# A change to a kernel

A Trainium2 kernel in raw Bass for eight cores. Each change is traced through the code before it is run; then its result is given, and at the end why.

## The inputs

From the reference program:

~~~python
D_MODEL = 1024
BATCH = 1
SEQ = 512
DEPTH = 1
MEM_LEN = 256
MLA_HEADS = 8
MLA_Q_RANK = 256
MLA_KV_RANK = 128
MLA_NOPE = 64
MLA_ROPE = 32
MLA_V = 64
ROPE_THETA = 10000.0
SB_HEADS = 8
SB_HEAD_DIM = 64
X_HEADS = 4
X_HEAD_DIM = 128
D_FF = -(-8 * D_MODEL // (3 * 256)) * 256
Q_BLOCK = 128
EPS = 1e-6
SB_WIDTH = SB_HEADS * SB_HEAD_DIM
IN_SPLITS = (MLA_Q_RANK, MLA_KV_RANK, MLA_ROPE, SB_WIDTH, SB_WIDTH, SB_WIDTH, D_MODEL, D_MODEL)
D_IN = MLA_Q_RANK + MLA_KV_RANK + MLA_ROPE + 3 * SB_WIDTH + 2 * D_MODEL
kernel_name = "hybrid_mla_stickbreaking_gated_block"
_drawn_inputs = setup_inputs
def setup_inputs(seed: int = 0) -> dict:
    key = jax.random.key(seed)
    ks = jax.random.split(key, 24)
    def w(k, shape, fan_in):
        return jax.random.normal(k, shape, jnp.float32) * (fan_in ** -0.5)
    def gain(k, shape):
        return 1.0 + 0.01 * jax.random.normal(k, shape, jnp.float32)
    L = DEPTH
    return {
        "x": jax.random.normal(ks[0], (BATCH, SEQ, D_MODEL), jnp.float32),
        "mem": jax.random.normal(ks[1], (BATCH, MEM_LEN, D_MODEL), jnp.float32),
        "positions": jnp.broadcast_to(jnp.arange(SEQ, dtype=jnp.int32)[None, :], (BATCH, SEQ)),
        "g_mix": gain(ks[2], (L, D_MODEL)),
        "w_in": w(ks[3], (L, D_MODEL, D_IN), D_MODEL),
        "b_gate": 0.01 * jax.random.normal(ks[4], (L, 2, D_MODEL), jnp.float32),
        "g_q_lat": gain(ks[5], (L, MLA_Q_RANK)),
        "w_uq": w(ks[6], (L, MLA_Q_RANK, MLA_HEADS * (MLA_NOPE + MLA_ROPE)), MLA_Q_RANK),
        "g_kv_lat": gain(ks[7], (L, MLA_KV_RANK)),
        "w_ukv": w(ks[8], (L, MLA_KV_RANK, MLA_HEADS * (MLA_NOPE + MLA_V)), MLA_KV_RANK),
        "w_a_proj": w(ks[9], (L, MLA_HEADS * MLA_V, D_MODEL), MLA_HEADS * MLA_V),
        "w_b_proj": w(ks[10], (L, SB_WIDTH, D_MODEL), SB_WIDTH),
        "w_o": w(ks[11], (L, D_MODEL, D_MODEL), D_MODEL),
        "g_x": gain(ks[12], (L, D_MODEL)),
        "g_mem": gain(ks[13], (L, D_MODEL)),
        "w_xq": w(ks[14], (L, D_MODEL, X_HEADS * X_HEAD_DIM), D_MODEL),
        "w_xkv": w(ks[15], (L, D_MODEL, 2 * X_HEADS * X_HEAD_DIM), D_MODEL),
        "w_xo": w(ks[16], (L, X_HEADS * X_HEAD_DIM, D_MODEL), X_HEADS * X_HEAD_DIM),
        "g_ffn": gain(ks[17], (L, D_MODEL)),
        "w_gate": w(ks[18], (L, D_MODEL, D_FF), D_MODEL),
        "w_up": w(ks[19], (L, D_MODEL, D_FF), D_MODEL),
        "w_down": w(ks[20], (L, D_FF, D_MODEL), D_FF),
        "g_final": gain(ks[21], (D_MODEL,)),
    }
def setup_inputs(seed=0):
    import zlib
    import numpy as np
    out = dict(_drawn_inputs(seed))
    spreads = {}
    factors = {'g_mix': 8.0,
     'b_gate': 8.0,
     'g_q_lat': 8.0,
     'g_kv_lat': 8.0,
     'g_x': 8.0,
     'g_mem': 8.0,
     'g_ffn': 8.0,
     'g_final': 5.482}
    for name, (base, spread) in spreads.items():
        noise = np.random.default_rng([zlib.crc32(name.encode()), seed]).standard_normal(out[name].shape)
        drawn = base * np.exp(spread * noise) if base else spread * noise
        out[name] = __import__('jax').numpy.asarray(drawn.astype(out[name].dtype))
    for name, factor in factors.items():
        out[name] = (out[name] * factor).astype(out[name].dtype)
    return out
~~~

## The kernel

This version passes the check below. Parts that the changes do not touch are left out, as marked.

~~~python
from contextlib import ExitStack
import concourse.bass as bass
import numpy as np
from concourse import mybir
from concourse.alu_op_type import AluOpType as ALU
F32 = mybir.dt.float32
F32R = mybir.dt.float32r
I32 = mybir.dt.int32
ACT = mybir.ActivationFunctionType
AX_X = mybir.AxisListType.X
CORES = 8
P = 128
S = 512
OWN = S // CORES
D = 1024
KD = D // P
NT = S // P
MEM = 256
NH, NOPE, ROPE, DV = 8, 64, 32, 64
QK = NOPE + ROPE
QR, KVR = 256, 128
# ... lines 22 to 29 left out
MLA_SCALE = QK ** -0.5
# ... lines 31 to 34 left out
KB = 1024
C_CQ, C_CKV, C_SBQ = 0, QR, QR + KVR + ROPE
C_SBK, C_SBV = C_SBQ + 512, C_SBQ + 1024
C_G = C_SBV + 512
VC = (KVR + ROPE + 512) // 2
VREST = VC - KVR - ROPE
# ... lines 41 to 62 stand in the diff
SLOT += [CYCLE[n % len(CYCLE)] for n in range(U_END - len(SLOT))]
TURN = [SLOT[:u + 1].count(SLOT[u]) for u in range(U_END)]
def build(nc, x, xo, mem, small, ukv, stream, out):
    with ExitStack() as ctx:
        arena0 = 16512
        at = [arena0]
        def sb_at(name, shape, dt, off):
            size = int(np.prod(shape[1:])) * 4
            assert off + size <= 229344, (name, off, size)
            return nc.alloc_sbuf_tensor_at(name, shape, dt, offset=off)
        def sb(name, shape, dt=F32):
            off = at[0]
            at[0] += (int(np.prod(shape[1:])) * 4 + 31) // 32 * 32
            return sb_at(name, shape, dt, off)
        def region(size):
            off = at[0]
# ... lines 79 to 89 left out
        eps_c, half_pi_c, one_c = consts[:, 0:1], consts[:, 1:2], consts[:, 2:3]
        rs_own, rs_q, rs_x, rs_xs, rs_f = (sb(n, [P, 1]) for n in ("rs_own", "rs_q", "rs_x", "rs_xs", "rs_f"))
# ... lines 92 to 104 left out
        h_own = sb("h_own", [P, KD, OWN])
# ... lines 106 to 108 left out
        sig = sb("sig", [P, 16, OWN])
# ... lines 110 to 115 left out
        dve_row = [sb(f"dve_row{n}", [P, S]) for n in range(3)]
# ... lines 117 to 119 left out
        c0 = at[0]
        mask_mla = sb("mask_mla", [P, S])
        c_raw = sb("c_raw", [P, NT, KVR + ROPE])
        kr_tmp, kr_one, kr = sb("kr_tmp", [P, NT, ROPE]), sb("kr_one", [P, NT, ROPE]), sb("kr", [P, NT, PAIRS, ROPE])
        cn_t, kr_t, q_abs = (sb(n, [P, S]) for n in ("cn_t", "kr_t", "q_abs"))
        q_rope = sb("q_rope", [P, 2, OWN])
        q_diag = sb("q_diag", [P, PAIRS, P])
        at[0] = max(at[0], c0 + 16 * KB)
        mask_sb = sb("mask_sb", [P, NT, OWN])
        cn = sb("cn", [P, NT, KVR])
        sbq_diag = sb("sbq_diag", [P, PAIRS, P])
        w_kv = sb("w_kv", [P, 1024])
        c1 = at[0]
        a0 = region(32 * KB)
        x_t, h_lo = sb_at("x_t", [P, KD, S], F32, a0), sb_at("h_lo", [P, KD, S], F32R, a0)
        h_hi = sb_at("h_hi", [P, KD, S], F32R, a0 + 16 * KB)
        probs, p_t, stick, sp = (sb_at(n, [P, NT, S], F32, a0 + 8 * KB * i) for i, n in enumerate(("probs", "p_t", "stick", "sp")))
        sp_after = [sb_at(f"sp_after{n}", [P, S], F32, a0 + 8 * KB + 2 * KB * n) for n in range(2)]
        sp_lo = sb_at("sp_lo", [P, NT, S], F32R, a0 + 24 * KB)
        after_lo = [sb_at(f"after_lo{n}", [P, S], F32R, a0 + 8 * KB + 2 * KB * n) for n in range(2)]
        o_lat = sb_at("o_lat", [P, S], F32, a0 + 12 * KB)
        xk, xv = sb_at("xk", [P, XH, MEM], F32, a0), sb_at("xv", [P, 2, S], F32, a0 + 4 * KB)
        b0 = region(16 * KB)
# ... lines 143 to 149 stand in the diff
        mem_t, mem_lo = sb_at("mem_t", [P, KD, MEM], F32, at[0]), sb("mem_lo", [P, KD, MEM], F32R)
        rs_mem = sb("rs_mem", [P, MEM])
        xq_t = sb_at("xq_t", [P, XH, OWN], F32, at[0])
        mem_sq = sb("mem_sq", [P, MEM])
        xout_t = sb_at("xout_t", [P, XH, OWN], F32, at[0])
        mem_sum = sb("mem_sum", [P, MEM])
        w_raw, w_lo = [], []
        for s in range(RING):
            off = region(8 * KB)
            w_raw.append(sb_at(f"w_raw{s}", [P, 2048], F32, off))
            w_lo.append(sb_at(f"w_lo{s}", [P, 2048], F32R, off))
        assert c1 - c0 >= 24 * KB
        spare = [slot_x, slot_m, slot_h, c0, c0 + 8 * KB, c0 + 16 * KB, b0, a0 + 8 * KB, a0 + 16 * KB, a0 + 24 * KB, b0 + 8 * KB]
# ... lines 163 to 165 left out
        ps = [ctx.enter_context(nc.psum_tensor(f"ps{b}", [P, S], F32)) for b in range(8)]
# ... lines 167 to 172 left out
        dve_step, act_step = sem("dve_step"), sem("act_step")
        unit_done, stat_mm, rs_ok = sem("unit_done"), sem("stat_mm"), sem("rs_ok")
# ... lines 175 to 181 left out
        kt_mm, cn_t_ok, kr_t_ok, sbk_mm, sbk_ok, q_abs_mm, q_abs_ok = map(
            sem, ("kt_mm", "cn_t_ok", "kr_t_ok", "sbk_mm", "sbk_ok", "q_abs_mm", "q_abs_ok"))
        sbq_row_ok, sbq_mm, sbq_ok = map(sem, ("sbq_row_ok", "sbq_mm", "sbq_ok"))
        s_mm, s_min_ok, e_ok, p_ok, p_t_mm, pt_act_ok, pt_dve_ok = map(
            sem, ("s_mm", "s_min_ok", "e_ok", "p_ok", "p_t_mm", "pt_act_ok", "pt_dve_ok"))
        o_lat_mm, o_lat_ok, uv_mm, oa_ok = map(sem, ("o_lat_mm", "o_lat_ok", "uv_mm", "oa_ok"))
        g_row_ok, g_mm, g_bias_ok, g_exp_ok, sig_ok = map(sem, ("g_row_ok", "g_mm", "g_bias_ok", "g_exp_ok", "sig_ok"))
        z_mm, z_ok, l_ok, sp_ok, sums_ok, w_mm, a_ok, pvb_mm, ob_ok = map(
            sem, ("z_mm", "z_ok", "l_ok", "sp_ok", "sums_ok", "w_mm", "a_ok", "pvb_mm", "ob_ok"))
        mem_stat, mn_ok, mem_hi_ok, mem_lo_ok, xv_ok, xk_ok = map(sem, ("mem_stat", "mn_ok", "mem_hi_ok", "mem_lo_ok", "xv_ok", "xk_ok"))
# ... lines 192 to 200 left out
        def fl(ap):
            return ap.bitcast(F32)
# ... lines 203 to 214 left out
        class Steps:
            def __init__(self, eng, s):
                self.eng, self.sem, self.n = eng, s, 0
            def link(self, ins):
                ins.then_inc(self.sem, 1)
                self.n += 1
                self.eng.wait_ge(self.sem, self.n)
        def arrived(eng, u):
            eng.wait_ge(raw_in[SLOT[u]], 16 * TURN[u])
# ... lines 224 to 227 left out
        def _(sp_q):
            def unit(u):
                if SLOT[u] in SLOT[:u]:
                    sp_q.wait_ge(unit_done, max(v for v in range(u) if SLOT[v] == SLOT[u]) + 1)
                elif SLOT[u] >= S_MORE:
                    sp_q.wait_ge(pvb_mm, 2)
                elif SLOT[u] >= S_EARLY:
                    sp_q.wait_ge(uv_mm, 1)
                    sp_q.wait_ge(z_ok, NT)
# ... lines 237 to 243 stand in the diff
                        part = stream[OFFS[u] + i * P * c // 2:OFFS[u] + (i + 1) * P * c // 2]
                        sp_q.dma_start(w_raw[SLOT[u]][:, i * c // 2:(i + 1) * c // 2], part.rearrange("(p c) -> p c", p=P)).then_inc(done, 16)
                    return
                sp_q.dma_start(w_raw[SLOT[u]][:, 0:c], stream[OFFS[u]:OFFS[u + 1]].rearrange("(p c) -> p c", p=P)).then_inc(raw_in[SLOT[u]], 16)
            def x_chunk(c):
                k0, k1 = X_CHUNKS[c]
                sp_q.dma_start(x_t[:, k0:k1, :], x[P * k0 * S:P * k1 * S].rearrange("(p k n) -> p k n", p=P, n=S)).then_inc(x_in[c], 16)
            def va_piece(s, p):
                k0, k1 = V_PIECES[s][p]
                done = va_in[s][p] if p < len(va_in[s]) else raw_in[s]
                sp_q.dma_start(w_raw[s][:, k0 * VC:k1 * VC],
# ... lines 255 to 261 left out
            sp_q.dma_start(xo_t[:, :, :], xo).then_inc(xo_in, 16)
            for u in range(2, U_END):
                unit(u)
                if u == SPLIT[2]:
                    sp_q.dma_start(par[:, R_QROW:R_END], small[:, R_QROW:R_END]).then_inc(rows_in, 16)
                if u == U_SBQ:
                    sp_q.dma_start(w_kv[:, :], ukv).then_inc(ukv_in, 16)
                    sp_q.dma_start(mem_t[:, :, :], mem).then_inc(mem_in, 16)
            for i in range(2):
                f = slice(4 * i, 4 * i + 4)
                sp_q.wait_ge(y_ok, i + 1)
                sp_q.dma_start(out[:, f, :], y_t[:, f, :]).then_inc(y_out, 16)
            sp_q.wait_ge(y_out, 32)
        @block.tensor
        def _(pe):
# ... lines 277 to 280 left out
            def by_depth(u, acts, bank, n, k_first=0, kts=4, start=True, stop=True):
# ... lines 282 to 287 left out
                last.then_inc(unit_done, 1)
# ... lines 289 to 291 left out
            def by_columns(u, acts, bank, k_first, start, stop, n=S):
                arrived(pe, u)
                w = w_raw[SLOT[u]]
                kts = 2048 // (2 * n)
                for kk in range(kts):
                    for i in range(2):
                        c = (2 * kk + i) * n
                        last = pe.matmul(ps[bank][i * OWN:(i + 1) * OWN, 0:n], acts[:, k_first + kk, :], w[:, c:c + n],
                                         start=start and kk == 0, stop=stop and kk == kts - 1)
                last.then_inc(unit_done, 1)
# ... lines 302 to 310 left out
            def two_units(u, acts, ready, banks, k_first, start, between):
# ... lines 312 to 315 left out
                quarter(u, acts, banks[1], k_first, 1, start, False).then_inc(unit_done, 1)
                between()
                quarter(u + 1, acts, banks[1], k_first + 2, 1, False, True).then_inc(unit_done, 1)
# ... lines 319 to 329 left out
            def flip(bank, row, n):
                for k in range(n):
                    last = pe.transpose(ps[bank][:, tok(k)], row[:, tok(k)], ident[:, :])
                return last
# ... lines 334 to 367 left out
            flip(7, act_row[0], 2).then_inc(cq_mm, 1)
# ... lines 369 to 372 left out
            pe.wait_ge(g_row_ok, 1)
            flip(7, dve_row[2], 4).then_inc(g_mm, 1)
# ... lines 375 to 377 left out
            def mem_keys(s, bank, first=0, steps=2 * KD):
                u = SPLIT[s]
                pe.wait_ge(lo_ok, split_count(s))
                for n in range(first, first + steps):
                    h, k = n // KD, n % KD
                    c = slice((h * KD + k) * P, (h * KD + k + 1) * P)
                    last = three(ps[bank][:, h * MEM:(h + 1) * MEM], w_hi[HI_SLOT[s]][:, c], w_lo[SLOT[u]][:, c],
                                 mem_hi[:, k, :], mem_lo[:, k, :], k == 0, k == KD - 1)
                if first + steps == 2 * KD:
                    last.then_inc(unit_done, 1)
            def mem_values(s, bank, first=0, steps=2 * KD):
                u = SPLIT[s]
                pe.wait_ge(lo_ok, split_count(s))
                for n in range(first, first + steps):
                    t, k = n // KD, n % KD
                    c = slice(k * 256, (k + 1) * 256)
                    last = three(ps[bank][:, t * 256:(t + 1) * 256], mem_hi[:, k, tok(t)], mem_lo[:, k, tok(t)],
                                 w_hi[HI_SLOT[s]][:, c], w_lo[SLOT[u]][:, c], k == 0, k == KD - 1)
                if first + steps == 2 * KD:
                    last.then_inc(unit_done, 1)
# ... lines 398 to 406 left out
            last.then_inc(unit_done, 1)
            pe.wait_ge(cn_ok, NT)
# ... lines 409 to 417 left out
            def sb_keys(u, s, m, bank):
                pe.wait_ge(lo_ok, split_count(s))
                for k in range(KD):
                    c = slice((m * KD + k) * P, (m * KD + k + 1) * P)
                    last = three(ps[bank][:, :], w_hi[HI_SLOT[s]][:, c], w_lo[SLOT[u]][:, c], h_hi[:, k, :], h_lo[:, k, :],
                                 k == 0, k == KD - 1)
                last.then_inc(unit_done if m else sbk_mm, 1)
# ... lines 425 to 427 left out
            pe.wait_ge(g_bias_ok, 1)
            flip(7, act_row[1], 4).then_inc(nope_mm, 1)
            pe.wait_ge(rope_row_ok, 1)
            flip(6, dve_row[0], 2).then_inc(rope_mm, 1)
            pe.wait_ge(sbv_b_ok, 4)
            sb_keys(U_SBK, 4, 1, 3)
# ... lines 434 to 436 left out
            pe.wait_ge(q_diag_ok, 2)
            pe.wait_ge(ukv_in, 16)
            for i in range(PAIRS):
                last = pe.matmul(ps[5][:, tok(i)], w_kv[:, tok(i)], q_diag[:, i, :], start=True, stop=True)
# ... lines 441 to 449 stand in the diff
            for i in range(PAIRS):
                if i >= 2:
                    pe.wait_ge(sbk_ok, i - 1)
                pe.matmul(ps[i][:, :], q_abs[:, tok(i)], cn_t[:, :], start=True, stop=False)
# ... lines 454 to 487 stand in the diff
            def add_product(t, w, hi, lo):
                pe.matmul(ps[t][:, :], w[:, :], hi, start=False, stop=True, skip_group_check=True)
                return pe.matmul(ps[t][:, :], w[:, :], lo, start=False, stop=True, skip_group_check=True)
            pe.wait_ge(tri_ok, 2)
            for n, t in enumerate((3, 2, 1, 0)):
# ... lines 493 to 496 left out
                if n >= 2:
                    pe.wait_ge(after_lo_ok, n - 1)
                    last = add_product(t, ones_r, after_hi[n - 2][:, :], after_lo[n - 2][:, :])
# ... lines 500 to 507 left out
            def values_product(n, t, pairs):
                for i in pairs:
                    bank = 6 if i < 2 else 3
# ... lines 511 to 531 left out
            for j in range(2):
                for part in range(2):
                    last = quarter(U_WO + j, m_t, 2 + part, 2 * j, part, j == 0, False)
                last.then_inc(unit_done, 1)
# ... lines 536 to 545 left out
            flip(6, act_row[1], 2).then_inc(xq_mm, 1)
# ... lines 547 to 568 left out
            def turn(b):
# ... lines 570 to 572 left out
                flip(3 + b % 2, act_row[b % 2], FN[b] // P).then_inc(f_mm, 1)
# ... lines 574 to 610 left out
            last.then_inc(unit_done, 1)
# ... lines 612 to 615 left out
        def _(act):
            steps = Steps(act, act_step)
            def inv_rms(dst, src, size):
                steps.link(act.activation(dst, src, ACT.Ln, scale=1.0 / size, bias=eps_c[0:dst.shape[0], :]))
                act.activation(dst, dst, ACT.Exp, scale=-0.5).then_inc(rs_ok, 1)
# ... lines 621 to 623 left out
            def split_hi(s, pieces=1, piece=0):
                u = SPLIT[s]
                if s < 2 and piece < V_PIECES[s][-1][0]:
                    act.wait_ge(va_in[s][[k0 <= piece < k1 for k0, k1 in V_PIECES[s]].index(True)], 16)
                else:
                    arrived(act, u)
                if HI_SLOT[s] in HI_SLOT[:s]:
                    act.wait_ge(unit_done, max(SPLIT[n] for n in range(s) if HI_SLOT[n] == HI_SLOT[s]) + 1)
                c = UNITS[u][1] // pieces
                part = slice(piece * c, (piece + 1) * c)
                act.activation(w_hi[HI_SLOT[s]][:, part], w_raw[SLOT[u]][:, part], ACT.Copy).then_inc(hi_ok, 1)
# ... lines 635 to 637 left out
            act.activation(tri_r[:, :], neg_tri[:, :], ACT.Copy).then_inc(tri_ok, 1)
            act.activation(ones_r[:, :], neg_ones[:, :], ACT.Copy).then_inc(tri_ok, 1)
            act.wait_ge(small_in, 16)
            for k in range(KD):
                act.wait_ge(x_in[X_CHUNK[k]], 16)
                act.activation(h_hi[:, k, :], x_t[:, k, :], ACT.Copy, scale=par[:, R_MIX + k:R_MIX + k + 1]).then_inc(h_hi_ok, 1)
# ... lines 644 to 652 left out
            act.wait_ge(unit_done, 2)
            for t in range(NT):
                act.wait_ge(c_raw_ok, t + 1)
                act.activation(sbv[:, t, 0:VREST], ps[t][:, KVR + ROPE:VC], ACT.Copy, scale=rs_tok[:, t:t + 1]).then_inc(sbv_a_ok, 1)
            act.wait_ge(stat_mm, 2)
            inv_rms(rs_own[:, :], ps[6][:, 0:1], D)
            act.wait_ge(unit_done, U_CQ + 1)
            act.activation(act_row[0][:, 0:QR], ps[5][:, 0:QR], ACT.Copy, scale=rs_own[:, :]).then_inc(cq_row_ok, 1)
# ... lines 661 to 666 left out
            act.activation(cos_t[:, :, :], turns[:, :, :], ACT.Sin, bias=half_pi_c).then_inc(trig_ok, 1)
# ... lines 668 to 672 left out
            def rest_out(t):
                act.activation(sbv[:, t, VREST:S], ps[t][:, 0:VC], ACT.Copy, scale=rs_tok[:, t:t + 1]).then_inc(sbv_b_ok, 1)
            act.wait_ge(unit_done, SPLIT[3] + 1)
# ... lines 676 to 678 left out
            act.wait_ge(unit_done, U_UQ + 1)
            act.activation(act_row[1][:, :], ps[5][:, :], ACT.Copy, scale=rs_q[:, :]).then_inc(qn_row_ok, 1)
            rest_out(2)
            rest_out(3)
            split_hi(5)
            act.wait_ge(kt_mm, 1)
            act.activation(cn_t[:, :], ps[0][:, :], ACT.Copy).then_inc(cn_t_ok, 1)
            act.wait_ge(sbk_mm, 1)
            act.activation(sbk[:, 0, :], ps[2][:, :], ACT.Copy).then_inc(sbk_ok, 1)
            act.wait_ge(unit_done, U_SBK + 1)
            act.activation(sbk[:, 1, :], ps[3][:, :], ACT.Copy).then_inc(sbk_ok, 1)
            act.wait_ge(q_abs_mm, 1)
            act.wait_ge(mem_stat, 1)
            act.activation(q_abs[:, :], ps[5][:, :], ACT.Copy).then_inc(q_abs_ok, 1)
            inv_rms(rs_mem[:, :], ps[1][:, 0:MEM], D)
# ... lines 694 to 700 stand in the diff
                act.activation(xk[:, 2 * n:2 * n + 2, :], ps[bank][:, :].rearrange("p (h n) -> p h n", h=2), ACT.Copy).then_inc(xk_ok, 1)
            def values_out(u, n, bank):
                act.wait_ge(unit_done, u + 1)
                act.activation(xv[:, :, 256 * n:256 * (n + 1)], ps[bank][:, :].rearrange("p (t n) -> p t n", t=2), ACT.Copy).then_inc(xv_ok, 1)
            act.wait_ge(mn_ok, 1)
            act.activation(mem_hi[:, :, :], mem_t[:, :, :], ACT.Copy).then_inc(mem_hi_ok, 1)
            for i in range(PAIRS):
# ... lines 708 to 722 stand in the diff
            def sums_hi(n):
                act.wait_ge(sums_ok, n + 1)
                act.activation(after_hi[n][:, :], sp_after[n][:, :], ACT.Copy).then_inc(after_hi_ok, 1)
            for n, t in enumerate((3, 2, 1, 0)):
                act.wait_ge(z_ok, n + 1)
                steps.link(act.activation(stick[:, t, :], ps[t][:, :], ACT.Abs))
                steps.link(act.activation(stick[:, t, :], stick[:, t, :], ACT.Exp, scale=-1.0))
# ... lines 730 to 735 stand in the diff
            def row_out(i, bank):
                act.activation(act_row[0][:, i * 256:(i + 1) * 256], ps[bank][:, 0:256], ACT.Copy).then_inc(row_ok, 1)
            def rows_out(left, u, banks):
                act.wait_ge(left_mm, left)
                row_out(0, banks[0])
                act.wait_ge(unit_done, u + 1)
                row_out(1, banks[1])
            for n, t in enumerate((3, 2, 1, 0)):
                act.wait_ge(w_mm, n + 1)
                act.activation(stick[:, t, :], ps[t][:, :], ACT.Exp).then_inc(a_ok, 1)
                if n == 1:
                    act.wait_ge(unit_done, U_A + 2)
                    for i in range(2):
                        c = slice(i * 256, (i + 1) * 256)
                        act.activation(act_row[0][:, c], ps[4][:, c], ACT.Copy).then_inc(row_ok, 1)
# ... lines 751 to 762 left out
            act.wait_ge(unit_done, U_XQ + 2)
            act.activation(act_row[1][:, 0:256], ps[4][:, 0:256], ACT.Copy).then_inc(xq_row_ok, 1)
# ... lines 765 to 767 left out
            for h in range(2):
                act.activation(xp[:, h, :], ps[2][:, h * MEM:(h + 1) * MEM], ACT.Exp,
                               bias=stat_x[:, 4 + h:5 + h], scale=rs_xs[:, :], accum_out=stat_x[:, 8 + h:9 + h]).then_inc(xe_ok, 1)
            act.wait_ge(xt_mm, 1)
            act.activation(xp_t[:, :, :], ps[0][:, :].rearrange("p (k n) -> p k n", k=4), ACT.Copy).then_inc(xp_t_ok, 1)
# ... lines 773 to 777 left out
            def hidden_exp(b):
# ... lines 779 to 782 left out
                act.activation(f_e[b % 2][:, 0:n, :], gate_up(b)[:, :, 0, :], ACT.Exp, scale=-1.0).then_inc(f_exp_ok, 1)
            for b in range(NFB):
                if b:
                    hidden_exp(b - 1)
                act.wait_ge(unit_done, min(U_F + 4 * b + 4, U_DN))
                act.activation(act_row[b % 2][:, 0:FN[b]], ps[b % 2][:, 0:FN[b]], ACT.Copy, scale=rs_f[:, :]).then_inc(f_row_ok, 1)
            hidden_exp(NFB - 1)
            for i in range(2):
                act.wait_ge(unit_done, U_END - 1 + i)
# ... lines 792 to 796 left out
        def _(pool):
# ... lines 798 to 810 left out
            pool.wait_ge(cn_ok, NT)
            pool.wait_ge(small_in, 16)
            pool.wait_ge(rows_in, 16)
            pool.tensor_scalar(mask_mla[:, :], par[:, R_KROW:R_KROW + S], par[:, R_QI:R_QI + 1], NEG, ALU.is_gt, ALU.mult).then_inc(masks_ok, 1)
            for t in range(NT):
                pool.tensor_scalar(mask_sb[:, t, :], par[:, R_QROW:R_QROW + OWN], par[:, R_KI + t:R_KI + t + 1], NEG, ALU.is_le, ALU.mult).then_inc(masks_ok, 1)
# ... lines 817 to 825 left out
        def _(dve):
            steps = Steps(dve, dve_step)
            def split_lo(s, pieces=1, piece=0):
                u = SPLIT[s]
                c = UNITS[u][1] // pieces
                part = slice(piece * c, (piece + 1) * c)
                dve.wait_ge(hi_ok, split_count(s, piece))
                dve.tensor_tensor(w_lo[SLOT[u]][:, part], w_raw[SLOT[u]][:, part], fl(w_hi[HI_SLOT[s]][:, part]), ALU.subtract).then_inc(lo_ok, 1)
# ... lines 834 to 839 left out
            for k in range(KD):
# ... lines 841 to 843 left out
                dve.scalar_tensor_tensor(out=h_lo[:, k, :], in0=x_t[:, k, :], scalar=par[:, R_MIX + k:R_MIX + k + 1],
                                         in1=fl(h_hi[:, k, :]), op0=ALU.mult, op1=ALU.subtract).then_inc(h_ok, 1)
# ... lines 846 to 850 left out
            dve.tensor_tensor(h_own[:, :, :], xo_t[:, :, :], gain(R_MIX, KD), ALU.mult).then_inc(h_own_ok, 1)
# ... lines 852 to 856 left out
            dve.wait_ge(unit_done, 2)
            for t in range(NT):
                dve.tensor_scalar(c_raw[:, t, :], ps[t][:, 0:KVR + ROPE], rs_tok[:, t:t + 1], None, ALU.mult).then_inc(c_raw_ok, 1)
# ... lines 860 to 864 left out
            steps.link(dve.tensor_copy(pos_f[:, :], par[:, R_POS:R_POS + NT + 1].bitcast(I32)))
            steps.link(dve.tensor_tensor(a, par[:, R_FREQ:R_FREQ + ROPE].unsqueeze(1).to_broadcast([P, NT + 1, ROPE]),
                                         pos_f[:, :].unsqueeze(2).to_broadcast([P, NT + 1, ROPE]), ALU.mult))
            for unit in (4096.0, 1.0):
                steps.link(dve.tensor_scalar(tn, a, 1.0 / (2 * np.pi * unit), magic, ALU.mult, ALU.add))
                steps.link(dve.tensor_scalar(tn, tn, magic, unit, ALU.subtract, ALU.mult))
                for c in (c1, c2, c3):
                    steps.link(dve.scalar_tensor_tensor(out=a, in0=tn, scalar=-c, in1=a, op0=ALU.mult, op1=ALU.add))
# ... lines 873 to 881 stand in the diff
            dve.wait_ge(rs_ok, 2)
            split_lo(3)
            dve.wait_ge(cq_mm, 1)
            dve.reduce_sum(cq_sum[:, :, :], halves_of(7, 2), AX_X).then_inc(cq_sum_ok, 1)
            dve.wait_ge(cq_sum_ok, 1)
            dve.tensor_tensor(cq_t[:, :, :], cq_sum[:, :, :], gain(R_Q, 2), ALU.mult).then_inc(cq_t_ok, 1)
            def rope(out, tmp, src, trig):
                h = ROPE // 2
                dve.tensor_tensor(tmp(0, h), src(h, ROPE), trig(sin_t, 0, h), ALU.mult)
                dve.tensor_tensor(tmp(h, ROPE), src(0, h), trig(sin_t, h, ROPE), ALU.mult)
                steps.link(dve.tensor_tensor(out, src(0, ROPE), trig(cos_t, 0, ROPE), ALU.mult))
                return dve.tensor_tensor(out, out, tmp(0, ROPE), ALU.add)
            dve.wait_ge(trig_ok, 2)
            dve.wait_ge(c_raw_ok, NT)
            rope(kr_one[:, :, :], lambda i, j: kr_tmp[:, :, i:j], lambda i, j: c_raw[:, :, KVR + i:KVR + j],
                 lambda tr, i, j: tr[:, 0:NT, i:j]).then_inc(kr_ok, 1)
            dve.wait_ge(kr_ok, 1)
            dve.tensor_copy(kr[:, :, :, :], kr_one[:, :, :].unsqueeze(2).to_broadcast([P, NT, PAIRS, ROPE])).then_inc(kr_ok, 1)
            dve.wait_ge(rs_ok, 3)
# ... lines 901 to 907 stand in the diff
            dve.wait_ge(unit_done, U_UQ + 1)
            steps.link(dve.tensor_scalar(dve_row[2][:, 0:NH * ROPE], ps[6][:, 0:NH * ROPE], rs_q[:, :], None, ALU.mult))
            heads = [t[:, 0:NH * ROPE].rearrange("p (h d) -> p h d", h=NH) for t in (dve_row[0], rope_tmp, dve_row[2])]
            rope(heads[0], lambda i, j: heads[1][:, :, i:j], lambda i, j: heads[2][:, :, i:j],
                 lambda tr, i, j: tr[:, NT:NT + 1, i:j].to_broadcast([P, NH, j - i])).then_inc(rope_row_ok, 1)
            dve.tensor_scalar(dve_row[1][:, :], ps[4][:, :], rs_own[:, :], None, ALU.mult).then_inc(sbq_row_ok, 1)
            def diagonal(dst, bank, done):
                for half in range(2):
                    r = slice(half * OWN, (half + 1) * OWN)
                    dve.reduce_sum(dst[r, :, r], halves_of(bank, PAIRS, r), AX_X).then_inc(done, 1)
            dve.tensor_scalar(rs_z[:, :], rs_tok[:, :], SB_SCALE, None, ALU.mult).then_inc(rs_z_ok, 1)
            dve.wait_ge(kt_mm, 2)
            dve.tensor_copy(kr_t[:, :], ps[1][:, :]).then_inc(kr_t_ok, 1)
            split_lo(5)
# ... lines 922 to 925 left out
            dve.reduce_sum(q_rope[:, :, :], halves_of(6, 2), AX_X).then_inc(q_rope_ok, 1)
            dve.wait_ge(sbq_mm, 1)
            diagonal(sbq_diag, 7, sbq_ok)
            dve.wait_ge(rs_ok, 5)
            for k in range(KD):
# ... lines 931 to 941 stand in the diff
            dve.wait_ge(e_ok, PAIRS)
# ... lines 943 to 957 stand in the diff
                z = ps[t][:, :].rearrange("p (h n) -> p h n", h=NH)
                dve.scalar_tensor_tensor(out=z, in0=z, scalar=rs_z[:, t:t + 1],
                                         in1=mask_sb[:, t:t + 1, :].to_broadcast([P, NH, OWN]), op0=ALU.mult, op1=ALU.add).then_inc(z_ok, 1)
            def softplus(n):
                t = 3 - n
                dve.wait_ge(l_ok, n + 1)
                dve.scalar_tensor_tensor(out=sp[:, t, :], in0=ps[t][:, :], scalar=0.0, in1=stick[:, t, :],
                                         op0=ALU.max, op1=ALU.add).then_inc(sp_ok, 1)
                if n in (1, 2):
                    dve.wait_ge(sp_ok, n + 1)
                    if n == 2:
                        dve.wait_ge(sums_ok, 1)
                    earlier = sp[:, 3, :] if n == 1 else sp_after[0][:, :]
                    dve.tensor_tensor(sp_after[n - 1][:, :], sp[:, t, :], earlier, ALU.add).then_inc(sums_ok, 1)
            def soft_lo(n):
                t = 3 - n
                dve.wait_ge(sp_hi_ok, n + 1)
                if n < 3:
                    dve.wait_ge(sums_ok, max(n, 1))
                dve.tensor_tensor(sp_lo[:, t, :], sp[:, t, :], fl(sp_hi[t][:, :]), ALU.subtract).then_inc(sp_lo_ok, 1)
            def sums_lo(n):
                dve.wait_ge(after_hi_ok, n + 1)
# ... lines 980 to 993 stand in the diff
            sums_lo(1)
            soft_lo(3)
            dve.wait_ge(unit_done, U_XV + 1)
            dve.tensor_copy(xv[:, :, 0:256], ps[7][:, :].rearrange("p (t n) -> p t n", t=2)).then_inc(xv_ok, 1)
            def halves(n):
# ... lines 999 to 1004 stand in the diff
                dve.wait_ge(pvb_mm, g + 1)
                for half in range(2):
                    r = slice(half * OWN, (half + 1) * OWN)
                    dve.tensor_copy(ob_t[r, 2 * g:2 * g + 2, :],
                                    ps[bank][r, 0:2 * P].rearrange("p (i n) -> p i n", i=2)[:, :, r]).then_inc(ob_ok, 1)
            split_lo(8)
            dve.wait_ge(m_a_ok, 2)
            for i, f in halves(2):
                steps.link(dve.tensor_tensor(m_t[:, f, :], cut((7, 6)[i], 4), sig[:, KD + 4 * i:KD + 4 * i + 4, :], ALU.mult))
                dve.tensor_tensor(m_t[:, f, :], m_t[:, f, :], m_a[:, f, :], ALU.add).then_inc(m_ok, 1)
            split_lo(9)
            def residual(n, new, old, banks, added, h, row, done=None):
                for i, f in halves(n):
                    dve.tensor_tensor(new[:, f, :], cut(banks[i], 4), old[:, f, :], ALU.add).then_inc(added, 1)
                    dve.wait_ge(added, i + 1)
                    ins = dve.tensor_tensor(h[:, f, :], new[:, f, :], gain(row + 4 * i, 4), ALU.mult)
# ... lines 1021 to 1032 left out
            dve.tensor_scalar(stat_x[:, 4:6], stat_x[:, 0:2], rs_xs[:, :], -1.0, ALU.mult, ALU.mult).then_inc(xmax_ok, 1)
            dve.wait_ge(xe_ok, 2)
            steps.link(dve.reciprocal(stat_x[:, 12:14], stat_x[:, 8:10]))
            for h in range(2):
                dve.tensor_scalar(xp[:, h, :], xp[:, h, :], stat_x[:, 12 + h:13 + h], None, ALU.mult).then_inc(xp_ok, 1)
            for g, bank in enumerate((1, 4)):
                dve.wait_ge(xpv_mm, g + 1)
                dve.tensor_copy(xout_t[:, 2 * g:2 * g + 2, :], cut(bank, 2)).then_inc(xout_ok, 1)
# ... lines 1041 to 1043 left out
            for b in range(NFB):
# ... lines 1045 to 1050 left out
                dve.tensor_tensor(f_t[:, 4 * b:4 * b + n, :], gate_up(b)[:, :, 1, :], s, ALU.mult).then_inc(f_ok, 1)
            steps.link(residual(5, x4_t, x3_t, (7, 2), x4_ok, y_t, R_FINAL))
            dve.wait_ge(rs_ok, 8)
            for i in range(2):
                f = slice(4 * i, 4 * i + 4)
                dve.tensor_tensor(y_t[:, f, :], y_t[:, f, :], rs_end[:, :].unsqueeze(1).to_broadcast([P, 4, OWN]), ALU.mult).then_inc(y_ok, 1)
def kernel(x, mem, positions, g_mix, w_in, b_gate, g_q_lat, w_uq, g_kv_lat, w_ukv, w_a_proj, w_b_proj, w_o, g_x, g_mem,
# ... lines 1058 to 1063 left out
    w_in, w_uq, w_ukv, w_xkv = (_np.asarray(w)[0] for w in (w_in, w_uq, w_ukv, w_xkv))
# ... lines 1065 to 1068 left out
    def by_k(w, per):
        r = rows(w)
        return [r[:, k:k + per, :].reshape(P, -1) for k in range(0, r.shape[1], per)]
    def by_tile(w):
        r = rows(w).reshape(P, KD, -1, P).transpose(0, 2, 1, 3)
        return [r[:, m:m + 2].reshape(P, -1) for m in range(0, r.shape[1], 2)]
    def blocks(w, n=S):
        return [w[:, c:c + n] for c in range(0, w.shape[1], n)]
    def by_sides(w):
        tiles = blocks(w, P)
        return by_k(cat(tiles[0::2] + tiles[1::2], 1), 2048 // w.shape[1])
    v_cols = cat([w_in[:, C_CKV:C_SBQ], w_in[:, C_SBV:C_G]], 1)
    uq = w_uq.reshape(QR, NH, QK)
# ... lines 1082 to 1090 stand in the diff
    assert [u.shape[1] for u in units] == [c for _, c in UNITS]
    pieces = [units[s][:, k0 * VC:k1 * VC] for s in range(2) for k0, k1 in V_PIECES[s]]
    stream = cat([u.reshape(-1) for u in pieces + units[2:-1] + [units[-1][:, :1024], units[-1][:, 1024:]]])
    kv = w_ukv.reshape(KVR, NH, NOPE + DV)
    uk = kv[:, :, :NOPE].reshape(KVR, PAIRS, 2 * NOPE).transpose(2, 1, 0).reshape(P, S)
    ukv = _np.ascontiguousarray(cat([uk, kv[:, :, NOPE:].reshape(KVR, S)], 1))
# ... lines 1097 to 1121 left out
~~~

## The check

Each version is built for the chip and then run in the instruction-level simulator with its race detector on. The run must end, and the outputs must be finite and agree with the reference within bounds. A version can fail by a data race, a semaphore race, a deadlock, NaN or inf, wrong values, a read of memory that it has not written, or a refusal by the build. The simulator fills memory that was never written with NaN and refuses most reads of bytes that still belong to an earlier tile.

## Change 1, to the kernel above

~~~diff
--- before.py
+++ after.py
@@ -41,22 +41,22 @@
 R_MIX, R_X, R_MEM, R_FFN, R_FINAL, R_BIAS, R_Q = 0, 8, 16, 24, 32, 40, 56
 R_FREQ, R_QI, R_KI, R_POS, R_QROW, R_KROW, R_KV, R_END = 58, 90, 91, 95, 100, 164, 676, 804
 UNITS = ([("va", 4 * VC)] * 2 + [("cq", KD * QR)] + [("vb", 4 * VC)] + [("gate", 2048)] * 4 + [("vb", 4 * VC)]
-         + [("sbq", 2048)] * 2 + [("uq", 2 * NH * QK)] + [("sbk", 2048)] * 2 + [("gate", 2048)] * 4 + [("xk", 2048), ("xv", 2048)]
+         + [("sbq", 2048)] * 2 + [("uq", 2 * NH * QK)] + [("sbk", 2048)] + [("gate", 2048)] * 4 + [("sbk", 2048), ("xk", 2048), ("xv", 2048)]
          + [("a", 2048)] * 2 + [("b", 2048)] * 2 + [("xk", 2048)] + [("wo", 2048)] * 4 + [("xq", 2048)] * 2 + [("xv", 2048)]
          + [("xo", 2048)] * 2 + [("ffn", 2048)] * 22 + [("down", 2048)] * 11)
-(U_CQ, U_SBQ, U_UQ, U_SBK, U_XK, U_XV, U_A, U_B, U_XK2, U_WO, U_XQ, U_XV2, U_XO, U_F, U_DN, U_END) = (
-    2, 9, 11, 12, 18, 19, 20, 22, 24, 25, 29, 31, 32, 34, 56, 67)
-U_G = (4, 5, 6, 7, 14, 15, 16, 17)
+(U_CQ, U_SBQ, U_UQ, U_SBK, U_SBK2, U_XK, U_XV, U_A, U_B, U_XK2, U_WO, U_XQ, U_XV2, U_XO, U_F, U_DN, U_END) = (
+    2, 9, 11, 12, 17, 18, 19, 20, 22, 24, 25, 29, 31, 32, 34, 56, 67)
+U_G = (4, 5, 6, 7, 13, 14, 15, 16)
 OFFS = [0]
 for _name, _cols in UNITS:
     OFFS.append(OFFS[-1] + P * _cols)
-SPLIT = (0, 1, 3, 8, 12, 13, U_XK, U_XV, U_XK2, U_XV2)
+SPLIT = (0, 1, 3, 8, U_SBK, U_SBK2, U_XK, U_XV, U_XK2, U_XV2)
 PIECES = 4
 WARM, FILL = 16, 6
 X_CHUNKS = ((0, 1), (1, 2), (2, 3), (3, 4), (4, 6), (6, 8))
 X_CHUNK = [c for c, (k0, k1) in enumerate(X_CHUNKS) for _ in range(k0, k1)]
 V_PIECES = (((0, 1), (1, 2), (2, 3), (3, 4)), ((0, 2), (2, 4)))
-HI_SLOT = [n % 2 if SPLIT[n] < U_XK else 0 for n in range(len(SPLIT))]
+HI_SLOT = [0, 1, 0, 1, 0, 1, 0, 2, 0, 0]
 RING, S_X, S_M, S_H, S_SCORES, S_EARLY, S_MORE, SLOTS = 7, 7, 8, 9, 10, 12, 14, 18
 CYCLE = [4, 5, 6, 10, 11, 0, 12, 13, 1, 2, 3, 14, 15, 16, 17]
 SLOT = [u % S_H for u in range(U_XK)] + list(range(S_M)) + [S_H, 10, 11, 0, 12, 13, 1, 2, 3, 14, 15, 16, 17]
@@ -143,7 +143,7 @@
         x_sq = sb_at("x_sq", [P, KD, S], F32, b0)
         sbk, sbv = sb_at("sbk", [P, PAIRS, S], F32, b0), sb_at("sbv", [P, NT, S], F32, b0 + 8 * KB)
         h0 = region(16 * KB)
-        w_hi = [sb_at(f"w_hi{s}", [P, 2048], F32R, h0 + 8 * KB * s) for s in range(2)]
+        w_hi = [sb_at(f"w_hi{s}", [P, 2048], F32R, off) for s, off in enumerate((h0, h0 + 8 * KB, a0 + 16 * KB))]
         mem_hi = sb_at("mem_hi", [P, KD, MEM], F32R, h0 + 8 * KB)
         f_t = sb_at("f_t", [P, FF // P, OWN], F32, h0 + 8 * KB)
         f_s = [sb_at(f"f_s{n}", [P, 4, OWN], F32, h0 + 14 * KB + KB * n) for n in range(2)]
@@ -237,7 +237,7 @@
                 elif SLOT[u] >= S_SCORES:
                     sp_q.wait_ge(s_min_ok, PAIRS)
                 elif SLOT[u] == S_H:
-                    sp_q.wait_ge(unit_done, U_G[-1] + 1)
+                    sp_q.wait_ge(unit_done, U_SBK2 + 1)
                 c = UNITS[u][1]
                 if u == U_END - 1:
                     for i, done in enumerate((last_in, raw_in[SLOT[u]])):
@@ -441,9 +441,15 @@
             last.then_inc(q_abs_mm, 1)
             pe.wait_ge(sbq_row_ok, 1)
             flip(7, dve_row[1], 4).then_inc(sbq_mm, 1)
+            pe.wait_ge(cn_t_ok, 1)
+            for j in range(4):
+                by_columns(U_G[4 + j], h_own, 0, 2 * j, j == 0, j == 3)
             pe.wait_ge(q_rope_ok, 1)
-            sb_keys(U_SBK + 1, 5, 0, 4)
-            sb_keys(U_SBK + 1, 5, 1, 6)
+            sb_keys(U_SBK2, 5, 0, 4)
+            pe.wait_ge(sbq_ok, 2)
+            pe.wait_ge(g_row_ok, 2)
+            flip(7, dve_row[2], 4).then_inc(g_mm, 1)
+            sb_keys(U_SBK2, 5, 1, 6)
             pe.wait_ge(q_abs_ok, 1)
             pe.wait_ge(cn_t_ok, 1)
             pe.wait_ge(rs_ok, 5)
@@ -454,34 +460,31 @@
             for i in range(PAIRS):
                 r = slice(i * ROPE, (i + 1) * ROPE)
                 pe.matmul(ps[i][:, :], q_rope[r, :, :], kr_t[r, :], start=False, stop=True).then_inc(s_mm, 1)
-            for j in range(4):
-                by_columns(U_G[4 + j], h_own, 5, 2 * j, j == 0, j == 3)
+            pe.wait_ge(mem_lo_ok, 1)
+            mem_keys(6, 5)
             pe.wait_ge(p_ok, PAIRS)
             for t in range(NT):
                 for i in range(PAIRS):
                     last = pe.transpose(ps[t][:, tok(i)], probs[:, i, tok(t)], ident[:, :])
                 last.then_inc(p_t_mm, 1)
-            pe.wait_ge(sbq_ok, 2)
-            pe.wait_ge(g_row_ok, 2)
-            flip(7, dve_row[2], 4).then_inc(g_mm, 1)
-            pe.wait_ge(mem_lo_ok, 1)
-            mem_keys(6, 5)
+            pe.wait_ge(g_bias_ok, 2)
+            mem_values(7, 7, 0, 9)
             pe.wait_ge(pt_act_ok, 2)
             pe.wait_ge(pt_dve_ok, 2)
             pe.wait_ge(sbk_ok, 4)
-            for t in range(NT):
-                last = pe.matmul(ps[6][:, :], cn[:, t, :], p_t[:, t, :], start=t == 0, stop=t == NT - 1)
-            last.then_inc(o_lat_mm, 1)
             for t in (3, 2, 1, 0):
                 for i in range(PAIRS):
                     last = pe.matmul(ps[t][:, tok(i)], sbk[:, i, tok(t)], sbq_diag[:, i, :], start=i == 0, stop=True, skip_group_check=True)
                 last.then_inc(z_mm, 1)
+            for t in range(NT):
+                last = pe.matmul(ps[6][:, :], cn[:, t, :], p_t[:, t, :], start=t == 0, stop=t == NT - 1)
+            last.then_inc(o_lat_mm, 1)
+            mem_values(7, 7, 9, 4)
             pe.wait_ge(o_lat_ok, 1)
             for i in range(PAIRS):
                 last = pe.matmul(ps[6][:, tok(i)], w_kv[:, S + i * P:S + (i + 1) * P], o_lat[:, tok(i)], start=True, stop=True)
             last.then_inc(uv_mm, 1)
-            pe.wait_ge(g_bias_ok, 2)
-            mem_values(7, 7)
+            mem_values(7, 7, 13, 3)
             pe.wait_ge(oa_ok, 2)
             by_columns(U_A, oa_t, 4, 0, True, False)
             by_columns(U_A + 1, oa_t, 4, 2, False, True)
@@ -694,7 +697,7 @@
             split_hi(6)
             act.wait_ge(sbk_mm, 2)
             act.activation(sbk[:, 2, :], ps[4][:, :], ACT.Copy).then_inc(sbk_ok, 1)
-            act.wait_ge(unit_done, U_SBK + 2)
+            act.wait_ge(unit_done, U_SBK2 + 1)
             act.activation(sbk[:, 3, :], ps[6][:, :], ACT.Copy).then_inc(sbk_ok, 1)
             def keys_out(u, n, bank):
                 act.wait_ge(unit_done, u + 1)
@@ -708,15 +711,16 @@
                 act.wait_ge(s_min_ok, i + 1)
                 act.activation(probs[:, i, :], probs[:, i, :], ACT.Exp, bias=stat[:, i:i + 1], scale=-1.0,
                                accum_out=stat[:, 4 + i:5 + i]).then_inc(e_ok, 1)
+            split_hi(7)
+            act.wait_ge(g_bias_ok, 2)
+            steps.link(act.activation(sig[:, :, :], sig[:, :, :], ACT.Exp, scale=-1.0))
+            steps.link(act.activation(sig[:, :, :], sig[:, :, :], ACT.Ln, bias=one_c))
+            act.activation(sig[:, :, :], sig[:, :, :], ACT.Exp, scale=-1.0).then_inc(sig_ok, 1)
             for t in range(2):
                 act.wait_ge(p_t_mm, t + 1)
                 act.activation(p_t[:, t, :], ps[t][:, :], ACT.Copy).then_inc(pt_act_ok, 1)
-            act.wait_ge(g_bias_ok, 2)
-            act.activation(sig[:, :, :], sig[:, :, :], ACT.Exp, scale=-1.0).then_inc(g_exp_ok, 1)
+            act.wait_ge(p_t_mm, NT)
             keys_out(U_XK, 0, 5)
-            split_hi(7)
-            act.wait_ge(o_lat_mm, 1)
-            act.activation(o_lat[:, :], ps[6][:, :], ACT.Copy).then_inc(o_lat_ok, 1)
             def soft_hi(n):
                 act.wait_ge(sp_ok, n + 1)
                 act.activation(sp_hi[3 - n][:, :], sp[:, 3 - n, :], ACT.Copy).then_inc(sp_hi_ok, 1)
@@ -730,6 +734,9 @@
                 act.activation(stick[:, t, :], stick[:, t, :], ACT.Ln, bias=one_c).then_inc(l_ok, 1)
                 if n >= 1:
                     soft_hi(n - 1)
+                if n == 2:
+                    act.wait_ge(o_lat_mm, 1)
+                    act.activation(o_lat[:, :], ps[6][:, :], ACT.Copy).then_inc(o_lat_ok, 1)
             sums_hi(0)
             sums_hi(1)
             soft_hi(3)
@@ -873,9 +880,9 @@
             pi32 = 3.1415925
             steps.link(dve.tensor_scalar(a, a, pi32, -pi32, ALU.min, ALU.max))
             dve.scalar_tensor_tensor(out=tn, in0=a, scalar=-1.0, in1=a, op0=ALU.mult, op1=ALU.min).then_inc(trig_arg, 1)
-            def gate_row(g):
+            def gate_row(g, bank):
                 dve.wait_ge(unit_done, U_G[4 * g + 3] + 1)
-                dve.tensor_scalar(dve_row[2][:, :], ps[4 + g][:, :], rs_own[:, :], None, ALU.mult).then_inc(g_row_ok, 1)
+                dve.tensor_scalar(dve_row[2][:, :], ps[bank][:, :], rs_own[:, :], None, ALU.mult).then_inc(g_row_ok, 1)
             def gate_bias(g):
                 dve.wait_ge(g_mm, g + 1)
                 dve.tensor_tensor(sig[:, KD * g:KD * (g + 1), :], cut(7, KD), gain(R_BIAS + KD * g, KD), ALU.add).then_inc(g_bias_ok, 1)
@@ -901,7 +908,7 @@
             for t in range(NT):
                 dve.scalar_tensor_tensor(out=cn[:, t, :], in0=c_raw[:, t, 0:KVR], scalar=rs_c[:, t:t + 1],
                                          in1=par[:, R_KV:R_KV + KVR], op0=ALU.mult, op1=ALU.mult).then_inc(cn_ok, 1)
-            gate_row(0)
+            gate_row(0, 4)
             gate_bias(0)
             split_lo(4)
             dve.wait_ge(rs_ok, 4)
@@ -931,11 +938,14 @@
                 last = dve.scalar_tensor_tensor(out=mem_t[:, k, :], in0=mem_t[:, k, :], scalar=par[:, R_MEM + k:R_MEM + k + 1],
                                                 in1=rs_mem[:, :], op0=ALU.mult, op1=ALU.mult)
             last.then_inc(mn_ok, 1)
+            gate_row(1, 0)
             split_lo(6)
-            dve.wait_ge(mem_hi_ok, 1)
-            dve.tensor_tensor(mem_lo[:, :, :], mem_t[:, :, :], fl(mem_hi[:, :, :]), ALU.subtract).then_inc(mem_lo_ok, 1)
+            gate_bias(1)
             dve.wait_ge(masks_ok, NT + 1)
             for i in range(PAIRS):
+                if i == 2:
+                    dve.wait_ge(mem_hi_ok, 1)
+                    dve.tensor_tensor(mem_lo[:, :, :], mem_t[:, :, :], fl(mem_hi[:, :, :]), ALU.subtract).then_inc(mem_lo_ok, 1)
                 dve.wait_ge(s_mm, i + 1)
                 dve.tensor_tensor_reduce(out=probs[:, i, :], in0=ps[i][:, :], in1=mask_mla[:, :], scale=-MLA_SCALE, scalar=3.0e38,
                                          op0=ALU.add, op1=ALU.min, accum_out=stat[:, i:i + 1]).then_inc(s_min_ok, 1)
@@ -943,15 +953,10 @@
             steps.link(dve.reciprocal(stat[:, 8:12], stat[:, 4:8]))
             for i in range(PAIRS):
                 dve.tensor_scalar(probs[:, i, :], probs[:, i, :], stat[:, 8 + i:9 + i], None, ALU.mult).then_inc(p_ok, 1)
-            gate_row(1)
+            split_lo(7)
             for t in range(2, NT):
                 dve.wait_ge(p_t_mm, t + 1)
                 dve.tensor_copy(p_t[:, t, :], ps[t][:, :]).then_inc(pt_dve_ok, 1)
-            gate_bias(1)
-            dve.wait_ge(g_exp_ok, 1)
-            steps.link(dve.tensor_scalar(sig[:, :, :], sig[:, :, :], 1.0, None, ALU.add))
-            steps.link(dve.reciprocal(sig[:, :, :], sig[:, :, :]))
-            split_lo(7)
             dve.wait_ge(rs_z_ok, 1)
             for n, t in enumerate((3, 2, 1, 0)):
                 dve.wait_ge(z_mm, n + 1)
@@ -980,14 +985,14 @@
                 dve.wait_ge(sums_ok, 2)
                 dve.tensor_tensor(after_lo[n][:, :], sp_after[n][:, :], fl(after_hi[n][:, :]), ALU.subtract).then_inc(after_lo_ok, 1)
             softplus(0)
+            softplus(1)
+            soft_lo(0)
+            softplus(2)
+            soft_lo(1)
             dve.wait_ge(uv_mm, 1)
             for half in range(2):
                 r = slice(half * OWN, (half + 1) * OWN)
                 dve.tensor_copy(oa_t[r, :, :], ps[6][r, :].rearrange("p (i n) -> p i n", i=PAIRS)[:, :, r]).then_inc(oa_ok, 1)
-            softplus(1)
-            soft_lo(0)
-            softplus(2)
-            soft_lo(1)
             softplus(3)
             soft_lo(2)
             sums_lo(0)
@@ -999,6 +1004,7 @@
                 for i in range(2):
                     dve.wait_ge(comb_mm, 2 * n + i - 1)
                     yield i, slice(4 * i, 4 * i + 4)
+            dve.wait_ge(sig_ok, 1)
             for i, f in halves(1):
                 dve.tensor_tensor(m_a[:, f, :], cut((7, 5)[i], 4), sig[:, f, :], ALU.mult).then_inc(m_a_ok, 1)
             for g, bank in enumerate((6, 3)):
@@ -1082,9 +1088,10 @@
     uq = cat([uq[:, :, :NOPE].reshape(QR, -1)] + [uq[:, i::2, NOPE:].reshape(QR, -1) for i in range(2)], 1)
     x_keys = by_tile(w_xkv[:, :XH * XD])
     x_values = [by_k(w, KD) for w in blocks(w_xkv[:, XH * XD:], 256)]
+    sb_keys = by_tile(w_in[:, C_SBK:C_SBV])
     gates, vb = by_sides(w_in[:, C_G:C_G + D]) + by_sides(w_in[:, C_G + D:]), by_k(v_cols[:, VC:], 4)
     units = (by_k(v_cols[:, :VC], 4) + by_k(w_in[:, :QR], KD) + vb[:1] + gates[:4] + vb[1:]
-             + by_k(w_in[:, C_SBQ:C_SBK], 4) + by_k(uq, 2) + by_tile(w_in[:, C_SBK:C_SBV]) + gates[4:] + x_keys[:1] + x_values[0]
+             + by_k(w_in[:, C_SBQ:C_SBK], 4) + by_k(uq, 2) + sb_keys[:1] + gates[4:] + sb_keys[1:] + x_keys[:1] + x_values[0]
              + by_sides(w_a) + by_sides(w_b) + x_keys[1:] + by_sides(w_o) + by_sides(w_xq) + x_values[1] + by_sides(w_xo)
              + [u for g, v in zip(blocks(w_gate, FB), blocks(w_up, FB)) for u in by_k(cat([g, v], 1), 1024 // g.shape[1])]
              + by_sides(w_down[:-4 * P]) + [u for w in blocks(w_down[-4 * P:]) for u in by_sides(w)])
~~~

### Trace

1. The hunks, in order.
- Units: the second sbk unit moves to index 17 (U_SBK2), the gates to 13..16; SPLIT follows. HI_SLOT becomes [0,1,0,1,0,1,0,2,0,0].
- w_hi gains a third buffer, 8 KiB at `a0 + 16 * KB`.
- Sync: the S_H slot waits for unit_done 18.
- PE: the second gate group goes to bank 0, its flip to bank 7; sb_keys halves go around it; mem_keys(6,5) moves before the transposes; mem_values(7,7) is cut into steps 0-8, 9-12 and 13-15; scores z come before o_lat.
- ACT: split_hi(7) moves after the exps; sig becomes Exp, Ln, Exp; o_lat copy moves into the z loop at n == 2.
- DVE: gate_row takes a bank; gate_row(1,0), gate_bias(1), mem_lo, split_lo(7) and the oa_t copies move; sig arithmetic goes; a sig_ok wait is added.
- Host: sb_keys is cut in two in the stream.

2. Do unit order and host order agree? The stream has uq at 11, sb_keys[:1] at 12, gates[4:] at 13..16, sb_keys[1:] at 17 and x_keys[:1] at 18. UNITS lists the same, and U_XK remains 18. The counts agree.

3. Does slot S_H load too early? `SLOT` gives u = 18+8 = 26 the value S_H = 9. It now waits for unit_done 18, i.e. U_SBK2 + 1, one unit later than gate 16. PE increments in order 13..16 by by_columns, then 17 by `last.then_inc(unit_done if m else sbk_mm, 1)`. Nothing before that wait depends on unit 26, so no cycle arises here.

4. Bank 0 for the gates. The earlier content is read by ACT's `act.activation(cn_t[:, :], ps[0][:, :], ACT.Copy).then_inc(cn_t_ok, 1)`, and PE has `pe.wait_ge(cn_t_ok, 1)` before by_columns. The result is read by gate_row(1, 0) behind unit_done 17. The next writer, `pe.matmul(ps[i][:, :], q_abs...)` at i = 0, stands after `pe.wait_ge(g_row_ok, 2)`. Ordered on both sides.

5. Bank 7. The flip of dve_row[2] follows `pe.wait_ge(sbq_ok, 2)`, so diagonal() has finished both halves. gate_bias(1) reads it after g_mm 2. mem_values then writes bank 7 only after `pe.wait_ge(g_bias_ok, 2)`. dve_row[2] is rewritten by gate_row(1) after the rope row work; rope's reads of it precede the rope_row_ok increment, which PE waits on before its flip, and that precedes the gate matmuls.

6. Can DVE and PE block each other? DVE: mn_ok, gate_row(1), split_lo(6), gate_bias(1), then s_mm. gate_row(1) needs unit 16, whose by_columns need only cn_t_ok and the stream. split_lo(6) needs split_hi(6), which needs slot 0's last user SPLIT[4] = 12, so unit_done 13. gate_bias(1) needs g_mm 2, which PE reaches after sbq_ok and g_row_ok 2. At i == 2 DVE waits for mem_hi_ok; ACT reaches mem_hi after mn_ok, `act.wait_ge(unit_done, U_SBK2 + 1)` and the sbk[3] copy, before the exps. PE's mem_lo_ok wait follows all four s_mm. No cycle.

7. mem_hi shares h0 + 8 KiB with w_hi[1]. Its last user is split 5 (unit 17), and ACT has waited for unit_done 18 before writing mem_hi. That closes it, and also shows why split 7 could not use slot 1.

8. Now w_hi[2]. Its bytes are a0+16K..a0+24K. The layout line `for i, n in enumerate(("probs", "p_t", "stick", "sp"))` with `a0 + 8 * KB * i` puts stick at a0+16K, also 2048 fp32 per partition: the same bytes column for column. h_hi k = 0..3 also lies there.
h_hi against split_hi(7): ACT gets there after `act.wait_ge(s_min_ok, i + 1)` to i = 3, hence s_mm 4, hence after both sb_keys(U_SBK2) halves; MATMULs complete in program order per the Trainium skill's TensorE page. Safe.

9. stick against w_hi[2]. Question: has PE finished reading w_hi[2] before ACT writes stick? mem_values takes `t, k = n // KD, n % KD` and columns k*256..(k+1)*256.
- Steps 0-8: t = 0, k = 0..7, then t = 1, k = 0. Before z_mm; complete.
- Steps 9-12: t = 1, k = 1..4, columns 256..1279, issued after z_mm 4 and the o_lat matmuls.
- Steps 13-15: k = 5..7, columns 1280..2047, after o_lat_ok and uv.
ACT's z loop: n = 0 writes stick[:,3,:], columns 1536..2047; n = 1 stick[:,2,:], columns 1024..1535; n = 2 stick[:,1,:], columns 512..1023. Its only cross-engine waits before these writes are `act.wait_ge(z_ok, n + 1)` and, for the interleaved soft_hi, sp_ok. z_ok follows z_mm n+1 on DVE; sp_ok follows l_ok.

10. Neither wait covers PE steps 9-12, which stand after all four z_mm increments. Step 12 reads columns 1024..1279 while ACT at n = 1 writes 1024..1535; steps 10 and 11 read 512..1023 while n = 2 writes them. The `act.wait_ge(o_lat_mm, 1)` comes only after the n = 2 stick writes, and o_lat_mm is incremented before step 9 anyway. `o_lat_ok` holds PE only at the later uv matmuls. So read and write are unordered: a data race on SBUF.

11. Steps 13-15 are worse in value but ordered: stick[3] and stick[2] are written by ACT before o_lat_ok, and PE waits for o_lat_ok before reading columns 1280..2047. There PE certainly reads log(1+exp(-|z|)) instead of the rounded weights for the second token tile. Finite and wrong for half of the values product's columns in tile t = 1.

12. Other places, briefly. Bank 6 takes o_lat after `pe.wait_ge(sbk_ok, 4)`, so the sbk[3] copy has left it. sig is finished by the third activation, and the reader has `dve.wait_ge(sig_ok, 1)`; the first two are linked by Steps. oa_t copies after softplus(2) need uv_mm, which needs o_lat_ok at ACT's n = 2; that needs sp_ok 2 from soft_hi(1), given by softplus(1) earlier on DVE. No cycle. The unprinted body of three() cannot add a wait on the ACT side.

13. Ranking: two faults share one overlap. The unordered pair (mem_values steps 10-12 against stick[2] and stick[1]) comes earlier on PE than the certain overwrite in steps 13-15, and nothing orders it on any schedule, so a race detector should stop there before values are compared. The forecast is a data race, with wrong values second.

Verdict before the run: it fails with a data race (chance of passing: 4 in 100).

### Result

The version failed with a data race.

~~~text
RaceCondition: Single-core race (core 0)
WRITE(stick_127) without proper synchronization with prior op READ(w_hi2_142) which is PE instruction #522, but this WRITE is only synchronized with PE instructions through #514.
Prior Instruction I-963 :  PE Matmult out=[dt.float32@ps7_set+256:[[512, 128], [1, 256]]] in=[dt.float32r@w_hi2_142_set+512:[[2048, 128], [1, 256]], dt.float32r@mem_hi_143_set+640:[[2048, 128], [1, 128]]] start_tensor_calc=False stop_tensor_calc=False tile_size=(128, 128) tile_position=(0, 0) 
Current Instruction I-1801 : ACT Activation wait:S[z_ok]>=3 out=[dt.float32@stick_127_set+512:[[2048, 128], [1, 512]]] in=[dt.float32@ps1_set:[[512, 128], [1, 512]], 0, 1, 0] func=ActivationFunctionType.Abs  update:S[act_step]++1
~~~

## Trying a fix

Steps 9 and 10 found it: ACT's `stick` write at z_ok 3 is ordered only through PE #514, not the `w_hi2` read #522. Slot 0 suits split 7. Same slip: softplus(1) and softplus(2) write `sp_after` over `p_t[:, 0:2, :]` without `o_lat_mm`; DVE must wait for it.

~~~diff
--- before.py
+++ after.py
@@ -57,5 +57,5 @@
 X_CHUNK = [c for c, (k0, k1) in enumerate(X_CHUNKS) for _ in range(k0, k1)]
 V_PIECES = (((0, 1), (1, 2), (2, 3), (3, 4)), ((0, 2), (2, 4)))
-HI_SLOT = [0, 1, 0, 1, 0, 1, 0, 2, 0, 0]
+HI_SLOT = [0, 1, 0, 1, 0, 1, 0, 0, 0, 0]
 RING, S_X, S_M, S_H, S_SCORES, S_EARLY, S_MORE, SLOTS = 7, 7, 8, 9, 10, 12, 14, 18
 CYCLE = [4, 5, 6, 10, 11, 0, 12, 13, 1, 2, 3, 14, 15, 16, 17]
@@ -144,5 +144,5 @@
         sbk, sbv = sb_at("sbk", [P, PAIRS, S], F32, b0), sb_at("sbv", [P, NT, S], F32, b0 + 8 * KB)
         h0 = region(16 * KB)
-        w_hi = [sb_at(f"w_hi{s}", [P, 2048], F32R, off) for s, off in enumerate((h0, h0 + 8 * KB, a0 + 16 * KB))]
+        w_hi = [sb_at(f"w_hi{s}", [P, 2048], F32R, h0 + 8 * KB * s) for s in range(2)]
         mem_hi = sb_at("mem_hi", [P, KD, MEM], F32R, h0 + 8 * KB)
         f_t = sb_at("f_t", [P, FF // P, OWN], F32, h0 + 8 * KB)
@@ -985,4 +985,5 @@
                 dve.wait_ge(sums_ok, 2)
                 dve.tensor_tensor(after_lo[n][:, :], sp_after[n][:, :], fl(after_hi[n][:, :]), ALU.subtract).then_inc(after_lo_ok, 1)
+            dve.wait_ge(o_lat_mm, 1)
             softplus(0)
             softplus(1)
~~~

split_hi(7) now waits for unit_done 19, raised by mem_keys(6, 5), which needs nothing ACT does after its exps; split_hi(8) waits for 20. Neither closes a visible cycle, and no space is added. The DVE wait puts the `sp_after` writes behind the last `p_t` read, and PE reaches o_lat without any softplus. The risk left is another aliased buffer in a left-out line, exposed by z running before o_lat. Chance of passing: 84 in 100.

The patched version passed the check.

The run confirms that the two edits together pass; neither was run alone, and the patched version was not run on a chip. By the code the patch cures both overlaps. It gives up the third `w_hi` buffer, so `split_hi(7)` waits for `mem_keys(6, 5)`. The `o_lat_mm` wait also holds `softplus(0)`, whose `sp` write touches no byte of `p_t`; just before `softplus(1)` it would still cover both `sp_after` writes.

## Why change 1 failed

The deciding rule is in the Trainium skill, page "Trainium Architecture — The Big Picture": engines run in parallel and only semaphores order them. An increment covers no read that PE issues after it. Before the change split 7 used `w_hi[0]`, apart from `stick`. The o_lat reads of `p_t` were covered three times: PE issued them before the `z_mm` increments, which `softplus(1)` follows through `z_ok` and `l_ok`, ACT waited for `o_lat_mm` before its z loop, which `softplus(1)` follows through `l_ok`, and DVE waited for `uv_mm` before `softplus(1)`. The change moved the o_lat matmuls behind `z_mm`, ACT's `o_lat_mm` wait behind its third `l_ok` increment and the `uv_mm` wait behind `softplus(2)`, so all three covers went.

A chip would be harmed: steps 13 to 15 read overwritten weights whenever they run, because `o_lat_ok` places them after the `stick` writes for n = 0 and 1 (by the code, not run).

The trace in hindsight. The forecast was right, and steps 9 and 10 decided it.

Step 11 is false in "half of the values product's columns in tile t = 1": k is the contraction depth, so all 256 columns of t = 1 take wrong terms. Step 6 is false in "need only cn_t_ok and the stream": program order also puts the gates behind `q_diag_ok` and `sbq_row_ok`; `sbq_row_ok` comes from earlier DVE work.

Step 12 checked the `oa_t` move for cycles only and missed the `sp_after` overlap. No run reported that second race; it rests on the code.

The patched version has neither step 11's overwrite nor the second race: split 7 is back in `w_hi[0]`, and DVE waits for the o_lat matmuls.

To carry over. When a buffer is laid over another and its reader is cut into pieces, check for each piece that shares bytes with a later write of the overlay that this write is ordered, directly or through other waits, after the piece. When a wait moves later, or a read moves behind an increment that used to follow it, list every aliased write that the old order guarded.
